# A change to a kernel

A Trainium2 kernel in Tile. Each change is traced through the code before it is run; then its result is given, and at the end why.

## The inputs

From the reference program:

~~~python
D_MODEL = 1024
BATCH = 1
SEQ = 256
DEPTH = 2
GRID_W = 64
CTX_LEN = 256
MLSTM_HEADS = 4
MLSTM_HEAD_DIM = D_MODEL // MLSTM_HEADS
D_MLSTM = MLSTM_HEADS * MLSTM_HEAD_DIM
MLSTM_CHUNK = 64
QK_CONV = 5
N_GATES = 2 * 2 * MLSTM_HEADS
FOURIER_GROUPS = 4
D_FOURIER = D_MODEL
FOURIER_GROUP_DIM = D_FOURIER // FOURIER_GROUPS
D_CONV = D_MODEL
DW_KERNEL = 31
D_FF = 2816
N_BRANCH = 3
D_BRANCH = D_MODEL
ALPHA = (2 * DEPTH) ** 0.25
BETA = (8 * DEPTH) ** -0.25
LN_EPS = 1e-5
IN_SIZES = (D_MLSTM, D_MLSTM, D_MLSTM, N_GATES, D_MLSTM, D_FOURIER, D_CONV, D_CONV, N_BRANCH * D_MODEL)
N_IN = sum(IN_SIZES)
N_QKVG = 3 * D_MLSTM + N_GATES
kernel_name = "hybrid_mlstm_fnet_conformer_prefix_dit"
_drawn_inputs = setup_inputs
def setup_inputs(seed: int = 0) -> dict:
    key = jax.random.key(seed)
    ks = jax.random.split(key, 24)
    nrm = lambda k, s: jax.random.normal(k, s, dtype=jnp.float32)
    i_bias = 0.1 * nrm(ks[10], (DEPTH, 2, 1, MLSTM_HEADS))
    f_bias = jnp.linspace(3.0, 6.0, MLSTM_HEADS, dtype=jnp.float32) + 0.1 * nrm(ks[11], (DEPTH, 2, 1, MLSTM_HEADS))
    return {
        "x": nrm(ks[0], (BATCH, SEQ, D_MODEL)),
        "c": nrm(ks[1], (BATCH, D_MODEL)),
        "ctx": nrm(ks[2], (BATCH, CTX_LEN, D_MODEL)),
        "c_ctx": nrm(ks[3], (D_MODEL,)),
        "w_ada": nrm(ks[4], (DEPTH, D_MODEL, 9 * D_MODEL)) * (0.5 * D_MODEL ** -0.5),
        "b_ada": 0.02 * nrm(ks[5], (DEPTH, 9 * D_MODEL)),
        "ln_g": 1.0 + 0.02 * nrm(ks[6], (DEPTH, 3, D_MODEL)),
        "ln_b": 0.02 * nrm(ks[7], (DEPTH, 3, D_MODEL)),
        "ffn_w1": nrm(ks[8], (DEPTH, 2, D_MODEL, D_FF)) * D_MODEL ** -0.5,
        "ffn_w3": nrm(ks[9], (DEPTH, 2, D_MODEL, D_FF)) * D_MODEL ** -0.5,
        "ffn_w2": nrm(ks[12], (DEPTH, 2, D_FF, D_MODEL)) * (D_FF ** -0.5 * BETA),
        "w_in": nrm(ks[13], (DEPTH, D_MODEL, N_IN)) * D_MODEL ** -0.5,
        "b_gates": jnp.concatenate([i_bias, f_bias], axis=2).reshape(DEPTH, N_GATES),
        "qk_conv_w": nrm(ks[14], (DEPTH, QK_CONV, 2 * D_MLSTM)) * QK_CONV ** -0.5,
        "mh_norm_g": 1.0 + 0.02 * nrm(ks[15], (DEPTH, D_MLSTM)),
        "dw_w": nrm(ks[16], (DEPTH, DW_KERNEL, D_CONV)) * DW_KERNEL ** -0.5,
        "dw_b": 0.02 * nrm(ks[17], (DEPTH, D_CONV)),
        "conv_norm_g": 1.0 + 0.02 * nrm(ks[18], (DEPTH, D_CONV)),
        "conv_norm_b": 0.02 * nrm(ks[19], (DEPTH, D_CONV)),
        "w_branch": nrm(ks[20], (DEPTH, N_BRANCH, D_BRANCH, D_MODEL)) * D_BRANCH ** -0.5,
        "w_out": nrm(ks[21], (DEPTH, D_MODEL, D_MODEL)) * (D_MODEL ** -0.5 * BETA),
    }
def setup_inputs(seed=0):
    import zlib
    import numpy as np
    out = dict(_drawn_inputs(seed))
    spreads = {}
    factors = {'ctx': 2.706,
     'c_ctx': 3.442,
     'b_ada': 5.534,
     'mh_norm_g': 49.999,
     'dw_b': 8.0,
     'conv_norm_g': 38.649,
     'conv_norm_b': 36.773}
    for name, (base, spread) in spreads.items():
        noise = np.random.default_rng([zlib.crc32(name.encode()), seed]).standard_normal(out[name].shape)
        drawn = base * np.exp(spread * noise) if base else spread * noise
        out[name] = jnp.asarray(drawn.astype(out[name].dtype))
    for name, factor in factors.items():
        out[name] = (out[name] * factor).astype(out[name].dtype)
    return out
~~~

## The kernel

This version passes the check below.

~~~python
import math
from contextlib import ExitStack
import numpy as np
import concourse.bass as bass
from concourse import mybir
F32 = mybir.dt.float32
F32R = mybir.dt.float32r
AF = mybir.ActivationFunctionType
ALU = mybir.AluOpType
PSUM = bass.MemoryType.PSUM
L = 2
P = 128
D = 1024
KT = 8
TX = 256
NH = 4
DH = 256
FF = 2816
FT = 22
GROUPS = [range(0, 6), range(6, 14), range(14, 22)]
QKC = 5
DWC = 31
ALPHA = (2 * L) ** 0.25
EPS = 1e-5
GRID_W = 64
C_ADA = 0
C_LNG = 72
C_LNB = 96
C_QK = 120
C_MH = 200
C_DW = 208
C_DWB = 456
C_CNG = 464
C_CNB = 472
C_BG = 480
NPC = 481
T_Q, T_K, T_O, T_F, T_CV, T_CG, T_MG = 0, 8, 16, 24, 32, 40, 48
NST = 72
XR = slice(0, TX)
CR = slice(TX, 2 * TX)
def hybrid_kernel(tc, x, ctx, pos, cc, wada, pcol, w1, w3, w2a, w2b, wst, wv, wg, wbr, wout, dft, idn, out):
    nc = tc.nc
    es = ExitStack()
    cst = es.enter_context(tc.tile_pool(name="cst", bufs=1))
    wp = es.enter_context(tc.tile_pool(name="wp", bufs=5))
    sp = es.enter_context(tc.tile_pool(name="sp", bufs=NSLOT))
    sm = es.enter_context(tc.tile_pool(name="sm", bufs=4))
    mmp = es.enter_context(tc.tile_pool(name="mmp", bufs=4, space=PSUM))
    atp = es.enter_context(tc.tile_pool(name="atp", bufs=4, space=PSUM))
    drp = es.enter_context(tc.tile_pool(name="drp", bufs=1, space=bass.MemoryType.DRAM))
    cnt = [0]
    def nm(s):
        cnt[0] += 1
        return f"{s}_{cnt[0]}"
    def slot(name, w=512, dt=F32):
        return sp.tile([P, 516], dt, tag="S", name=nm(name))[:, :w]
    def small(name, w):
        return sm.tile([P, w], F32, tag=f"{name}", name=nm(name))
    def bank(pool, name):
        return pool.tile([P, 512], F32, tag="ps", name=nm(name))
    act = nc.scalar.activation
    V = nc.vector
    PE = nc.tensor
    ident = cst.tile([P, P], F32, name="ident")
    nc.sync.dma_start(out=ident, in_=idn)
    sc = cst.tile([P, KT, 32], F32, name="sc")
    cct = cst.tile([P, KT, 2], F32, name="cct")
    nc.sync.dma_start(out=cct, in_=cc)
    pc = cst.tile([P, L, NPC], F32, name="pc")
    nc.sync.dma_start(out=pc, in_=pcol)
    onem = cst.tile([P, P], F32, name="onem")
    nc.gpsimd.memset(onem, 1.0 / D)
    ones = cst.tile([P, TX], F32, name="ones")
    nc.gpsimd.memset(ones, 1.0)
    mhalf = cst.tile([P, 8], F32, name="mhalf")
    nc.gpsimd.memset(mhalf, -0.5)
    nc.gpsimd.memset(sc, 0.0)
    act(sc[:, :, 0:2], cct, AF.Silu)
    RT = cst.tile([P, 512], F32, name="RT")
    RM = cst.tile([P, 512], F32, name="RM")
    me = cst.tile([P, 2], F32, name="me")
    nc.gpsimd.memset(RT, 0.0)
    nc.gpsimd.memset(RM, 0.0)
    nc.gpsimd.memset(me, 0.0)
    dfh = cst.tile([P, 2, 512], F32R, name="dfh")
    dfl = cst.tile([P, 2, 512], F32R, name="dfl")
    ada = [cst.tile([P, 9, 2, KT], F32, name=f"ada{l}") for l in range(L)]
    mod = [cst.tile([P, 3, 2, 2, KT], F32, name=f"mod{l}") for l in range(L)]
    lng = cst.tile([P, L, 2, 24], F32, name="lng")
    qkw = cst.tile([P, L, 80], F32, name="qkw")
    dww = cst.tile([P, L, 256], F32, name="dww")
    mhg = cst.tile([P, L, KT], F32, name="mhg")
    def col(l, c):
        return pc[:, l, c:c + 1]
    def prep_params():
        for l in range(L):
            V.tensor_scalar(lng[:, l, 0, :], pc[:, l, C_LNG:C_LNG + 24], ALPHA, None, op0=ALU.mult)
            V.tensor_scalar(lng[:, l, 1, :], pc[:, l, C_LNB:C_LNB + 24], ALPHA, None, op0=ALU.mult)
            V.tensor_copy(qkw[:, l, 0:40], pc[:, l, C_QK:C_QK + 40])
            V.tensor_scalar(qkw[:, l, 40:80], pc[:, l, C_QK + 40:C_QK + 80], DH ** -0.5, None, op0=ALU.mult)
            V.tensor_scalar(dww[:, l, 0:248], pc[:, l, C_DW:C_DW + 248], 0.5, None, op0=ALU.mult)
            V.tensor_scalar(mhg[:, l, :], pc[:, l, C_MH:C_MH + 8], 0.5, None, op0=ALU.mult)
    def prep_dft():
        for k in range(2):
            t = slot("dftr")
            nc.sync.dma_start(out=t, in_=dft[:, k, :])
            act(dfh[:, k, :], t, AF.Copy)
            V.tensor_tensor(dfl[:, k, :], t, dfh[:, k, :].bitcast(F32), op=ALU.subtract)
    queue = []
    busy = [False]
    def bg(n):
        if busy[0]:
            return
        busy[0] = True
        while n > 0 and queue:
            try:
                next(queue[0])
                n -= 1
            except StopIteration:
                queue.pop(0)
        busy[0] = False
    def flush():
        while queue:
            bg(1)
    rate = [0.0]
    debt = [0.0]
    def tick():
        debt[0] += rate[0]
        n = int(debt[0])
        debt[0] -= n
        bg(n)
    def wchunk(src, w=1024):
        tick()
        with tc.high_priority(offset=PRE):
            raw = wp.tile([P, 1024], F32, tag="raw", name=nm("raw"))[:, :w]
            nc.sync.dma_start(out=raw, in_=src)
            hi = wp.tile([P, 1024], F32R, tag="hi", name=nm("whi"))[:, :w]
            lo = wp.tile([P, 1024], F32R, tag="lo", name=nm("wlo"))[:, :w]
            act(hi, raw, AF.Copy)
            V.tensor_tensor(lo, raw, hi.bitcast(F32), op=ALU.subtract)
        return hi, lo
    def split_into(h, l, src):
        act(h, src, AF.Copy)
        V.tensor_tensor(l, src, h.bitcast(F32), op=ALU.subtract)
    def mm3(ps, W, X, ks, cs, first=True, last=True):
        n = len(ks)
        for i, kt in enumerate(ks):
            wh = W[0][:, i * P:(i + 1) * P]
            wl = W[1][:, i * P:(i + 1) * P]
            xh, xl = X[kt][0][:, cs], X[kt][1][:, cs]
            PE.matmul(ps, wh, xh, start=first and i == 0, stop=False)
            PE.matmul(ps, wh, xl, start=False, stop=False)
            PE.matmul(ps, wl, xh, start=False, stop=last and i == n - 1)
    def proj(tiles, X, nk, T, halves):
        parts = [XR, CR] if halves and T == 512 else [slice(0, T)]
        for r in parts:
            for ps, W, *x_only in tiles:
                if r == XR or not any(x_only):
                    mm3(ps[:, r], W, X, range(nk), r)
    def streams(T):
        return [(0, XR)] if T == TX else [(0, XR), (1, CR)]
    def ada_job(l, v):
        ps = bank(atp, "adaps")
        for kt in range(KT):
            raw = wp.tile([P, 1024], F32, tag="raw", name=nm("araw"))
            nc.sync.dma_start(out=raw, in_=wada[l, kt * P:(kt + 1) * P, v * D:(v + 1) * D])
            for j in range(4):
                PE.matmul(ps[32 * j:32 * j + 32, 0:256], sc[:, kt, :], raw[:, 256 * j:256 * j + 256],
                          start=kt == 0, stop=kt == KT - 1)
            yield
        rows = slot("adar", 256)
        act(rows, ps[:, 0:256], AF.Copy)
        pt = bank(atp, "adat")
        for hf in range(2):
            PE.transpose(pt[:, hf * P:(hf + 1) * P], rows[:, hf * P:(hf + 1) * P], ident)
        view = pt[:, 0:256].rearrange("p (hf j q) -> p j hf q", hf=2, j=4)
        for s in range(2):
            V.tensor_tensor(ada[l][:, v, s, :].rearrange("p (j hf) -> p j hf", hf=2), view[:, :, :, s],
                            pc[:, l, C_ADA + 8 * v:C_ADA + 8 * v + 8].rearrange("p (j hf) -> p j hf", hf=2),
                            op=ALU.add)
        sub, kind = divmod(v, 3)
        if kind == 2 and sub != 1:
            V.tensor_scalar(ada[l][:, v, :, :], ada[l][:, v, :, :], 0.5, None, op0=ALU.mult)
        if kind == 1:
            for s in range(2):
                sh, scl = ada[l][:, v - 1, s, :], ada[l][:, v, s, :]
                A, B = mod[l][:, sub, 0, s, :], mod[l][:, sub, 1, s, :]
                if l == 0 and sub == 0:
                    V.tensor_scalar(A, scl, 1.0, None, op0=ALU.add)
                    V.tensor_copy(B, sh)
                    continue
                pl, ps_ = (l, sub - 1) if sub else (l - 1, 2)
                g = pc[:, pl, C_LNG + 8 * ps_:C_LNG + 8 * ps_ + 8]
                b = pc[:, pl, C_LNB + 8 * ps_:C_LNB + 8 * ps_ + 8]
                V.scalar_tensor_tensor(A, scl, 1.0, g, op0=ALU.add, op1=ALU.mult)
                V.scalar_tensor_tensor(B, scl, 1.0, b, op0=ALU.add, op1=ALU.mult)
                V.tensor_tensor(B, B, sh, op=ALU.add)
        yield
    def modcol(l, sub, which, s, dt):
        return mod[l][:, sub, which, s, dt:dt + 1]
    def gatecol(l, sub, s, dt):
        return ada[l][:, 3 * sub + 2, s, dt:dt + 1]
    class Norm:
        def __init__(self):
            self.acc = {}
        def add(self, s, y):
            if s not in self.acc:
                a = self.acc[s] = slot("acc")
                act(a[:, 256:512], y, AF.Square)
                V.tensor_copy(a[:, 0:256], y)
                return
            a = self.acc[s]
            q = slot("sq", 256)
            act(q, y, AF.Square)
            V.tensor_tensor(a[:, 0:256], a[:, 0:256], y, op=ALU.add)
            V.tensor_tensor(a[:, 256:512], a[:, 256:512], q, op=ALU.add)
        def stats(self, s):
            ps = bank(atp, "lnps")
            PE.matmul(ps, onem, self.acc[s], start=True, stop=True)
            tr = slot("lnT")
            V.transpose(tr, ps)
            v = tr.rearrange("p (b j) -> p b j", j=32)
            red = small("lnred", 16)
            V.tensor_tensor(red[:, 0:8], v[:, 0:8, 0], v[:, 0:8, 0], op=ALU.mult)
            V.scalar_tensor_tensor(red[:, 8:16], v[:, 8:16, 0], EPS, red[:, 0:8], op0=ALU.add, op1=ALU.subtract)
            rr = small("lnrr", 16)
            nc.gpsimd.tensor_tensor(rr[:, 0:8], red[:, 8:16], mhalf, op=ALU.pow)
            V.scalar_tensor_tensor(rr[:, 8:16], v[:, 0:8, 0], -1.0, rr[:, 0:8], op0=ALU.mult, op1=ALU.mult)
            bc = slot("lnbc")
            V.transpose(bc.rearrange("p (b j) -> p b j", j=32), rr.unsqueeze(2).to_broadcast([P, 16, 32]))
            return bc
    def norm_tile(bc, y):
        V.tensor_tensor(y, y, bc[:, 0:256], op=ALU.mult)
        V.tensor_tensor(y, y, bc[:, 256:512], op=ALU.add)
    def new_operand(T):
        return [(slot("opH", T, F32R), slot("opL", T, F32R)) for _ in range(KT)]
    def modulate(src, U, dt, l, sub, s, r):
        u = slot("u", 256)
        act(u, src, AF.Identity, scale=modcol(l, sub, 0, s, dt), bias=modcol(l, sub, 1, s, dt))
        split_into(U[dt][0][:, r], U[dt][1][:, r], u)
    def ln_close(N, s, r, ys, l, j, nxt, U):
        with tc.high_priority(offset=HP):
            bc = N.stats(s)
        for dt in range(KT):
            y = ys[dt][:, r]
            norm_tile(bc, y)
            modulate(y, U, dt, nxt[0], nxt[1], s, r)
    later = []
    def rescale(ys, l, j, T):
        for dt in range(KT):
            y = ys[dt][:, 0:T]
            act(y, y, AF.Identity, scale=lng[:, l, 0, 8 * j + dt:8 * j + dt + 1],
                bias=lng[:, l, 1, 8 * j + dt:8 * j + dt + 1])
    def run_later():
        while later:
            later.pop(0)()
    def ln_output(N, ys, l, j):
        bc = N.stats(0)
        hs = []
        for dt in range(KT):
            y = ys[dt][:, XR]
            norm_tile(bc, y)
            act(y, y, AF.Identity, scale=col(l, C_LNG + 8 * j + dt), bias=col(l, C_LNB + 8 * j + dt))
            if dt % 4 == 3:
                for tt in range(2):
                    ps = bank(atp, "outps")
                    for i in range(4):
                        PE.transpose(ps[:, i * P:(i + 1) * P], ys[dt - 3 + i][:, tt * P:(tt + 1) * P], ident)
                    o = slot("outs")
                    act(o, ps, AF.Copy)
                    nc.sync.dma_start(out=out[tt * P:(tt + 1) * P, (dt - 3) * P:(dt + 1) * P], in_=o)
    def residual(ps, ys, dt, l, sub, s, r, psr):
        V.scalar_tensor_tensor(ys[dt][:, r], ps[:, psr], gatecol(l, sub, s, dt), ys[dt][:, r],
                               op0=ALU.mult, op1=ALU.add)
    def closing(srcs, ys, l, sub, T, get_chunk, X, ks, nxt, post):
        N = Norm()
        tail = TAIL if T == 512 else 0
        U = None
        for dt in range(KT - tail):
            ps = bank(mmp, "clo")
            mm3(ps[:, 0:T], get_chunk(dt), X, ks, slice(0, T))
            for s, r in streams(T):
                residual(ps, ys, dt, l, sub, s, r, r)
                N.add(s, ys[dt][:, r])
        if tail:
            W = {dt: get_chunk(dt) for dt in range(KT - tail, KT)}
            for s, r in streams(T):
                for dt in range(KT - tail, KT):
                    ps = bank(mmp, "clo")
                    mm3(ps[:, 0:256], W[dt], X, ks, r)
                    residual(ps, ys, dt, l, sub, s, r, slice(0, 256))
                    N.add(s, ys[dt][:, r])
        if nxt is None:
            ln_output(N, ys, l, sub)
            return None
        U = new_operand(T)
        for s, r in streams(T):
            ln_close(N, s, r, ys, l, sub, nxt, U)
        later.append(lambda: rescale(ys, l, sub, T))
        return U
    def ffn(l, i, X, ys, T, nxt):
        sub = 2 * i
        G = {}
        def gated(fts, halves=False):
            tiles = []
            for ft in fts:
                for w in (w1, w3):
                    tiles.append((bank(mmp, "ffps"), wchunk(w[l, i, ft])))
            proj(tiles, X, KT, T, halves)
            for n, ft in enumerate(fts):
                p1, p3 = tiles[2 * n][0], tiles[2 * n + 1][0]
                sg = slot("sg", T)
                act(sg, p1[:, 0:T], AF.Silu)
                V.tensor_tensor(sg, p3[:, 0:T], sg, op=ALU.mult)
                G[ft] = (slot("gh", T, F32R), slot("gl", T, F32R))
                split_into(G[ft][0], G[ft][1], sg)
        gated([0, 1], True)
        run_later()
        for ft in range(2, 7):
            gated([ft])
        for gi, grp in enumerate(GROUPS):
            def chunk(dt):
                if gi == 0:
                    return wchunk(w2a[l, i, dt], 768)
                return wchunk(w2b[l, i, gi - 1, dt])
            if gi == 2:
                U = closing(None, ys, l, sub, T, chunk, G, list(grp), nxt, None)
                break
            for dt in range(KT):
                ps = bank(mmp, "w2ps")
                mm3(ps[:, 0:T], chunk(dt), G, list(grp), slice(0, T))
                for s, r in streams(T):
                    residual(ps, ys, dt, l, sub, s, r, r)
            for ft in grp:
                del G[ft]
            for ft in range(grp[-1] + 2, min(grp[-1] + 10, FT)):
                gated([ft])
        return U
    def conv_taps(dst, src, wcols, n, T):
        dv = dst.rearrange("p (s t) -> p s t", t=TX)
        sv = src.rearrange("p (s t) -> p s t", t=TX)
        for j in range(n):
            o = j - n // 2
            if o == 0:
                continue
            a, b = max(0, -o), TX - max(0, o)
            V.scalar_tensor_tensor(dv[:, :, a:b], sv[:, :, a + o:b + o], wcols[:, j:j + 1], dv[:, :, a:b],
                                   op0=ALU.mult, op1=ALU.add)
            yield
    def mixer(l, X, ys, nxt):
        TQ = 512 if l == 0 else TX
        last = l == L - 1
        hs = drp.tile([KT, P, TQ], F32, name=f"hs{l}")
        cs = drp.tile([KT, P, TQ], F32, name=f"cs{l}")
        pg = bank(mmp, "gps")
        first = [(pg, wchunk(wg[l]))]
        early = {}
        for t in (T_K, T_K + 1, T_Q):
            early[t] = bank(mmp, "qk")
            first.append((early[t], wchunk(wst[l, t]), t == T_Q and last))
        proj(first, X, KT, 512, True)
        run_later()
        for dt in range(KT):
            nc.sync.dma_start(out=hs[dt], in_=ys[dt][:, 0:TQ])
        gs = slot("gs")
        act(gs, pg, AF.Identity, bias=col(l, C_BG))
        lf = slot("lf")
        mn = slot("mn")
        act(lf, gs, AF.Abs)
        act(lf, lf, AF.Exp, scale=-1.0)
        act(lf, lf, AF.Ln, bias=ones[:, 0:1])
        V.tensor_scalar(mn, gs, 0.0, None, op0=ALU.min)
        V.tensor_tensor(lf, mn, lf, op=ALU.subtract)
        RF = slot("RF")
        for s, r in ((1, CR), (0, XR)):
            for d in range(2):
                q = 64 * d
                def rev(ap):
                    return ap[:, ::-1] if d else ap
                V.tensor_tensor_scan(rev(RF[q:q + 4, r]), ones[q + 32:q + 36, :], rev(lf[q + 32:q + 36, r]), 0.0,
                                     op0=ALU.mult, op1=ALU.add)
                V.tensor_tensor(RT[q:q + 4, r], gs[q:q + 4, r], RF[q:q + 4, r], op=ALU.subtract)
                V.tensor_tensor_scan(rev(RM[q:q + 4, r]), rev(RT[q:q + 4, r]), rev(RT[q:q + 4, r]),
                                     0.0 if s else me[q:q + 4, 0:1], op0=ALU.max, op1=ALU.max)
                V.tensor_tensor(RT[q + 32:q + 36, r], RF[q:q + 4, r], RM[q:q + 4, r], op=ALU.add)
                if s:
                    e = r.start if d else r.stop - 1
                    V.tensor_tensor(me[q:q + 4, 0:1], RF[q:q + 4, e:e + 1], RM[q:q + 4, e:e + 1], op=ALU.add)
                    V.tensor_copy(me[q:q + 4, 1:2], RM[q:q + 4, e:e + 1])
        pt = bank(atp, "gt")
        for tt in range(4):
            PE.transpose(pt[:, tt * P:(tt + 1) * P], RT[:, tt * P:(tt + 1) * P], ident)
        pv = pt.rearrange("p (t d q) -> p t d q", t=4, d=2)
        acol = small("acol", 32).rearrange("p (t d h) -> p t d h", t=4, d=2)
        enm = small("enm", 32).rearrange("p (t d h) -> p t d h", t=4, d=2)
        V.tensor_copy(acol, pv[:, :, :, 0:4])
        act(enm, pv[:, :, :, 32:36], AF.Exp, scale=-1.0)
        E = small("E", 16)
        idv = ident.rearrange("p (d q) -> p d q", d=2)[:, :, 0:4]
        for n in range(2):
            V.tensor_scalar(E[:, 8 * n:8 * n + 8].rearrange("p (d h) -> p d h", d=2), idv, me[:, 1 - n:2 - n], None,
                            op0=ALU.mult)
        pe = bank(atp, "pe")
        PE.matmul(pe[:, 0:16], ones[:, 0:P], E, start=True, stop=True)
        mend = small("mend", 16)
        V.tensor_copy(mend, pe[:, 0:16])
        tokw = small("tokw", 16).rearrange("p (t d h) -> p t d h", t=2, d=2)
        mb = mend[:, 0:8].rearrange("p (d h) -> p d h", d=2)
        for t in range(2):
            V.tensor_tensor(tokw[:, t], acol[:, 2 + t], mb, op=ALU.subtract)
        act(tokw, tokw, AF.Exp)
        NC = Norm()
        def conv_job(dt):
            pcv = bank(mmp, "cv")
            proj([(pcv, wchunk(wst[l, T_CV + dt]))], X, KT, TQ, False)
            yield
            pcg = bank(mmp, "cg")
            proj([(pcg, wchunk(wst[l, T_CG + dt]))], X, KT, TQ, False)
            yield
            z = slot("cz", TQ)
            act(z, pcg[:, 0:TQ], AF.Tanh, scale=0.5)
            V.scalar_tensor_tensor(z, z, 1.0, pcv[:, 0:TQ], op0=ALU.add, op1=ALU.mult)
            y = slot("cy", TQ)
            wc = dww[:, l, 31 * dt:31 * dt + 31]
            act(y, z, AF.Identity, scale=wc[:, 15:16], bias=col(l, C_DWB + dt))
            for n, _ in enumerate(conv_taps(y, z, wc, DWC, TQ)):
                if n % 2:
                    yield
            for s, r in streams(TQ):
                NC.add(s, y[:, r])
            nc.sync.dma_start(out=cs[dt], in_=y)
            yield
        for dt in range(KT):
            queue.append(conv_job(dt))
        rate[0] = 136.0 / 60
        Ha = [slot("ha", TQ) for _ in range(KT)]
        Vt = {}
        def qk_tile(t, tile, T):
            if t + tile in early:
                ps = early.pop(t + tile)
            else:
                ps = bank(mmp, "qk")
                proj([(ps, wchunk(wst[l, t + tile]))], X, KT, T, False)
            o = slot("qk", T)
            w = qkw[:, l, 5 * (t + tile):5 * (t + tile) + 5]
            act(o, ps[:, 0:T], AF.Identity, scale=w[:, 2:3])
            for _ in conv_taps(o, ps[:, 0:T], w, QKC, T):
                pass
            return o
        def v_pair(hp):
            Ws = [wchunk(wv[l, hp, c]) for c in range(4)]
            for t0 in (0, 2):
                pss = [bank(mmp, "v") for _ in range(2)]
                for kt in range(KT):
                    wh, wl = (w[:, (kt % 2) * 512:(kt % 2) * 512 + 512] for w in Ws[kt // 2])
                    for ps, tt in zip(pss, (t0, t0 + 1)):
                        xh, xl = (a[:, tt * P:(tt + 1) * P] for a in X[kt])
                        PE.matmul(ps, xh, wh, start=kt == 0, stop=False)
                        PE.matmul(ps, xh, wl, start=False, stop=False)
                        PE.matmul(ps, xl, wh, start=False, stop=kt == KT - 1)
                for ps, tt in zip(pss, (t0, t0 + 1)):
                    v = slot("v", 516)
                    vv = v.rearrange("p (h e) -> p h e", h=2)
                    act(vv[:, :, 0:256], ps.rearrange("p (h e) -> p h e", h=2), AF.Copy)
                    V.tensor_scalar(vv[:, :, 256:258], vv[:, :, 0:2], 1.0, 1.0, op0=ALU.min, op1=ALU.max)
                    Vt[2 * hp, tt] = v[:, 0:257]
                    Vt[2 * hp + 1, tt] = v[:, 258:515]
        def states(h, kT):
            pk = bank(atp, "pk")
            for st in range(2):
                for kt in range(2):
                    PE.transpose(pk[:, st * 256 + kt * P:st * 256 + kt * P + P],
                                 kT[kt][:, TX + st * P:TX + (st + 1) * P], ident)
            ktok = slot("ktok")
            act(ktok, pk, AF.Copy)
            C = []
            for d in range(2):
                vw = slot("vw", 516)
                for st in range(2):
                    V.tensor_scalar(vw[:, st * 258:st * 258 + 257], Vt[h, 2 + st], tokw[:, st, d, h:h + 1], None,
                                    op0=ALU.mult)
                c = slot("C", 516)
                for kt in range(2):
                    ps = bank(atp, "cps")
                    for st in range(2):
                        PE.matmul(ps[:, 0:257], ktok[:, st * 256 + kt * P:st * 256 + kt * P + P],
                                  vw[:, st * 258:st * 258 + 257], start=st == 0, stop=st == 1)
                    act(c[:, kt * 258:kt * 258 + 257], ps[:, 0:257], AF.Copy)
                C.append(c)
            return C
        def attend(h, s, qT, kT, C, so):
            c0 = TX * s
            pS = bank(atp, "pS")
            for st in range(2):
                for kt in range(2):
                    PE.matmul(pS[:, st * 256:(st + 1) * 256], kT[kt][:, c0 + st * P:c0 + (st + 1) * P],
                              qT[kt][:, c0:c0 + 256], start=kt == 0, stop=kt == 1)
            lay = [[(0, 0, 256), (256, 128, 128)], [(0, 0, 128), (128, 0, 256)]]
            Pm, qW = [], []
            for d in range(2):
                pb = bank(atp, "pb")
                PE.matmul(pb[:, 0:256], ident[:, 64 * d + h:64 * d + h + 1].to_broadcast([P, P]), RM[:, c0:c0 + 256],
                          start=True, stop=True)
                pm = slot("pm", 384)
                for st, (c, t, n) in enumerate(lay[d]):
                    act(pm[:, c:c + n], pb[:, t:t + n], AF.Exp, scale=-1.0, bias=acol[:, 2 * s + st, d, h:h + 1])
                    dc = c + (st * P - t)
                    sgn = -1 if d else 1
                    nc.gpsimd.affine_select(pm[:, dc:dc + P], pm[:, dc:dc + P], pattern=[[sgn, P]],
                                            compare_op=ALU.is_ge, fill=0.0, base=0, channel_multiplier=-sgn)
                    V.tensor_tensor(pm[:, c:c + n], pS[:, st * 256 + t:st * 256 + t + n], pm[:, c:c + n], op=ALU.mult)
                Pm.append(pm)
                if s == 0:
                    w = slot("wd", 256)
                    act(w, pb[:, 0:256], AF.Exp, scale=-1.0, bias=mend[:, 8 + 4 * d + h:9 + 4 * d + h])
                    qw = slot("qw")
                    for kt in range(2):
                        V.tensor_tensor(qw[:, kt * 256:(kt + 1) * 256], qT[kt][:, 0:256], w, op=ALU.mult)
                    qW.append(qw)
            hh = slot("hh")
            for tt in range(2):
                ho = hh[:, tt * 256:(tt + 1) * 256]
                rc = small("rc", 2)
                for d in range(2):
                    pn = bank(atp, "pn")
                    terms = []
                    for st, (c, t, n) in enumerate(lay[d]):
                        if t <= tt * P < t + n:
                            cc_ = c + tt * P - t
                            terms.append((Pm[d][:, cc_:cc_ + P], Vt[h, 2 * s + st]))
                    if s == 0:
                        for kt in range(2):
                            terms.append((qW[d][:, kt * 256 + tt * P:kt * 256 + (tt + 1) * P],
                                          C[d][:, kt * 258:kt * 258 + 257]))
                    for n, (a, b) in enumerate(terms):
                        PE.matmul(pn[:, 0:257], a, b, start=n == 0, stop=n == len(terms) - 1)
                    act(rc[:, d:d + 1], pn[:, 256:257], AF.Abs)
                    V.tensor_scalar(rc[:, d:d + 1], rc[:, d:d + 1], enm[:, 2 * s + tt, d, h:h + 1], None, op0=ALU.max)
                    V.reciprocal(rc[:, d:d + 1], rc[:, d:d + 1])
                    if d == 0:
                        act(ho, pn[:, 0:256], AF.Copy, scale=rc[:, 0:1])
                    else:
                        V.scalar_tensor_tensor(ho, pn[:, 0:256], rc[:, 1:2], ho, op0=ALU.mult, op1=ALU.add)
                st6 = small("st6", 6)
                mv = small("mv", 2)
                V.bn_stats(st6, ho)
                V.bn_aggr(mv, st6)
                rs = small("rs", 2)
                V.tensor_scalar(rs[:, 0:1], mv[:, 1:2], EPS, None, op0=ALU.add)
                nc.gpsimd.tensor_tensor(rs[:, 1:2], rs[:, 0:1], mhalf[:, 0:1], op=ALU.pow)
                V.tensor_scalar(ho, ho, mv[:, 0:1], rs[:, 1:2], op0=ALU.subtract, op1=ALU.mult)
            pT = bank(atp, "pT")
            for vt in range(2):
                for tt in range(2):
                    PE.transpose(pT[:, vt * 256 + tt * P:vt * 256 + tt * P + P],
                                 hh[:, tt * 256 + vt * P:tt * 256 + vt * P + P], ident)
            for vt in range(2):
                V.tensor_tensor(Ha[2 * h + vt][:, c0:c0 + 256], pT[:, vt * 256:(vt + 1) * 256],
                                so[vt][:, c0:c0 + 256], op=ALU.mult)
        for h in range(NH):
            kT = [qk_tile(T_K, 2 * h + i, 512) for i in range(2)]
            if h % 2 == 0:
                v_pair(h // 2)
            qT = [qk_tile(T_Q, 2 * h + i, TQ) for i in range(2)]
            so = []
            for i in range(2):
                dt = 2 * h + i
                ps = bank(mmp, "o")
                proj([(ps, wchunk(wst[l, T_O + dt]))], X, KT, TQ, False)
                o = slot("so", TQ)
                act(o, ps[:, 0:TQ], AF.Tanh, scale=0.5)
                act(o, o, AF.Identity, scale=mhg[:, l, dt:dt + 1], bias=mhg[:, l, dt:dt + 1])
                so.append(o)
            C = states(h, kT)
            for s, r in reversed(streams(TQ)):
                attend(h, s, qT, kT, C, so)
        merged = [None] * KT
        def branch(b, H):
            for dt in range(KT):
                pm_ = bank(mmp, "mg")
                proj([(pm_, wchunk(wst[l, T_MG + 8 * b + dt]))], X, KT, TQ, False)
                th = slot("th", TQ)
                act(th, pm_[:, 0:TQ], AF.Tanh, scale=0.5)
                pb_ = bank(mmp, "br")
                proj([(pb_, wchunk(wbr[l, b, dt]))], H, KT, TQ, False)
                if b == 0:
                    merged[dt] = slot("mrg", TQ)
                    V.scalar_tensor_tensor(merged[dt], th, 1.0, pb_[:, 0:TQ], op0=ALU.add, op1=ALU.mult)
                else:
                    V.scalar_tensor_tensor(th, th, 1.0, pb_[:, 0:TQ], op0=ALU.add, op1=ALU.mult)
                    V.tensor_tensor(merged[dt], merged[dt], th, op=ALU.add)
        def operand_of(src):
            U = []
            for dt in range(KT):
                U.append((slot("opH", TQ, F32R), slot("opL", TQ, F32R)))
                split_into(U[dt][0], U[dt][1], src[dt])
            return U
        branch(0, operand_of(Ha))
        del Ha
        Hb = []
        for g in range(4):
            fT = []
            for i in range(2):
                ps = bank(mmp, "f")
                proj([(ps, wchunk(wst[l, T_F + 2 * g + i]))], X, KT, TQ, False)
                f = (slot("fh", TQ, F32R), slot("fl", TQ, F32R))
                split_into(f[0], f[1], ps[:, 0:TQ])
                fT.append(f)
            PQ = []
            for tt in range(TQ // P):
                ps = bank(atp, "pq")
                for ct in range(2):
                    fh, fl = (a[:, tt * P:(tt + 1) * P] for a in fT[ct])
                    PE.matmul(ps, fh, dfh[:, ct, :], start=ct == 0, stop=False)
                    PE.matmul(ps, fh, dfl[:, ct, :], start=False, stop=False)
                    PE.matmul(ps, fl, dfh[:, ct, :], start=False, stop=ct == 1)
                pq = (slot("pqh", 512, F32R), slot("pql", 512, F32R))
                act(pq[0][:, 0:256], ps[:, 0:256], AF.Copy)
                act(pq[0][:, 256:512], ps[:, 256:512], AF.Copy, scale=-1.0)
                V.tensor_tensor(pq[1][:, 0:256], ps[:, 0:256], pq[0][:, 0:256].bitcast(F32), op=ALU.subtract)
                V.scalar_tensor_tensor(pq[1][:, 256:512], ps[:, 256:512], -1.0, pq[0][:, 256:512].bitcast(F32),
                                       op0=ALU.mult, op1=ALU.subtract)
                PQ.append(pq)
            for jt in range(2):
                ps = bank(atp, "hb")
                for s, r in streams(TQ):
                    n = 0
                    for tt in range(2):
                        for part in range(2):
                            o = part * 256
                            ph, pl = (a[:, o + jt * P:o + jt * P + P] for a in PQ[2 * s + tt])
                            ch, cl = (a[:, tt, o:o + 256] for a in (dfh, dfl))
                            PE.matmul(ps[:, r], ph, ch, start=n == 0, stop=False)
                            PE.matmul(ps[:, r], ph, cl, start=False, stop=False)
                            PE.matmul(ps[:, r], pl, ch, start=False, stop=n == 3)
                            n += 1
                hb = (slot("opH", TQ, F32R), slot("opL", TQ, F32R))
                split_into(hb[0], hb[1], ps[:, 0:TQ])
                Hb.append(hb)
        branch(1, Hb)
        del Hb
        flush()
        rate[0] = 0.0
        bcs = [NC.stats(s) for s, r in streams(TQ)]
        Hc = []
        for dt in range(KT):
            y = slot("cn", TQ)
            nc.sync.dma_start(out=y, in_=cs[dt])
            for s, r in streams(TQ):
                norm_tile(bcs[s], y[:, r])
            act(y, y, AF.Silu, scale=col(l, C_CNG + dt), bias=col(l, C_CNB + dt))
            hc = (slot("opH", TQ, F32R), slot("opL", TQ, F32R))
            split_into(hc[0], hc[1], y)
            Hc.append(hc)
        branch(2, Hc)
        del Hc
        M = []
        ys = []
        for dt in range(KT):
            m = (slot("opH", TQ, F32R), slot("opL", TQ, F32R))
            act(m[0], merged[dt], AF.Copy, scale=0.5)
            V.scalar_tensor_tensor(m[1], merged[dt], 0.5, m[0].bitcast(F32), op0=ALU.mult, op1=ALU.subtract)
            M.append(m)
            merged[dt] = None
            y = slot("y", TQ)
            nc.sync.dma_start(out=y, in_=hs[dt])
            ys.append(y)
        U = closing(None, ys, l, 1, TQ, lambda dt: wchunk(wout[l, dt]), M, range(KT), nxt, None)
        return U, ys
    def run_now(job):
        for _ in job:
            pass
    run_now(ada_job(0, 0))
    run_now(ada_job(0, 1))
    prep_params()
    U = new_operand(512)
    ys = []
    for dt in range(KT):
        y = slot("y")
        nc.sync.dma_start(out=y[:, XR], in_=x[:, dt, :])
        nc.sync.dma_start(out=y[:, CR], in_=ctx[:, dt, :])
        p = slot("pos", 256)
        nc.sync.dma_start(out=p, in_=pos[:, dt, :])
        V.tensor_tensor(y[:, XR], y[:, XR], p, op=ALU.add)
        for s, r in streams(512):
            modulate(y[:, r], U, dt, 0, 0, s, r)
        act(y, y, AF.Copy, scale=ALPHA)
        ys.append(y)
    queue.extend(ada_job(0, v) for v in range(2, 9))
    rate[0] = 1.0
    U = ffn(0, 0, U, ys, 512, (0, 1))
    flush()
    rate[0] = 0.0
    prep_dft()
    U, ys = mixer(0, U, ys, (0, 2))
    queue.extend(ada_job(1, v) for v in range(9))
    rate[0] = 1.25
    U = ffn(0, 1, U, ys, 512, (1, 0))
    flush()
    U = ffn(1, 0, U, ys, 512, (1, 1))
    U, ys = mixer(1, U, ys, (1, 2))
    ffn(1, 1, U, ys, TX, None)
    es.close()
NSLOT = 54
PRE = 400
HP = 300
TAIL = 4
def _tiles(w, cols):
    *lead, K, M = w.shape
    n = len(lead)
    a = w.reshape(*lead, K // P, P, M // cols, cols)
    a = a.transpose(*range(n), n + 2, n + 1, n, n + 3)
    return np.ascontiguousarray(a).reshape(*lead, M // cols, P, K // P * cols)
def _cols(a):
    *lead, K = a.shape
    a = a.reshape(*lead, K // P, P)
    return np.moveaxis(a, -1, 0)
def _sincos(rows, cols, d):
    quarter = d // 4
    f = np.float32
    omega = f(1.0) / (f(10000.0) ** (np.arange(quarter, dtype=f) / f(quarter)))
    r = np.arange(rows, dtype=f)[:, None] * omega
    c = np.arange(cols, dtype=f)[:, None] * omega
    re = np.concatenate([np.sin(r), np.cos(r)], axis=-1)
    ce = np.concatenate([np.sin(c), np.cos(c)], axis=-1)
    emb = np.concatenate([np.broadcast_to(re[:, None, :], (rows, cols, d // 2)),
                          np.broadcast_to(ce[None, :, :], (rows, cols, d // 2))], axis=-1)
    return emb.reshape(rows * cols, d).astype(f)
def _feature_major(a):
    return np.ascontiguousarray(a.T.reshape(KT, P, -1).transpose(1, 0, 2))
def layout(i):
    i = {k: np.asarray(v) for k, v in i.items()}
    a = {}
    a["x"] = _feature_major(i["x"][0])
    a["ctx"] = _feature_major(i["ctx"][0])
    a["pos"] = _feature_major(_sincos(TX // GRID_W, GRID_W, D))
    a["cc"] = np.ascontiguousarray(np.stack([_cols(i["c"][0]), _cols(i["c_ctx"])], axis=-1))
    a["wada"] = np.ascontiguousarray(i["w_ada"])
    pc = np.zeros((P, L, NPC), np.float32)
    pc[:, :, C_ADA:C_ADA + 72] = _cols(i["b_ada"])
    pc[:, :, C_LNG:C_LNG + 24] = _cols(i["ln_g"]).reshape(P, L, 24)
    pc[:, :, C_LNB:C_LNB + 24] = _cols(i["ln_b"]).reshape(P, L, 24)
    pc[:, :, C_QK:C_QK + 80] = _cols(i["qk_conv_w"]).transpose(0, 1, 3, 2).reshape(P, L, 80)
    pc[:, :, C_MH:C_MH + 8] = _cols(i["mh_norm_g"])
    pc[:, :, C_DW:C_DW + 248] = _cols(i["dw_w"]).transpose(0, 1, 3, 2).reshape(P, L, 248)
    pc[:, :, C_DWB:C_DWB + 8] = _cols(i["dw_b"])
    pc[:, :, C_CNG:C_CNG + 8] = _cols(i["conv_norm_g"])
    pc[:, :, C_CNB:C_CNB + 8] = _cols(i["conv_norm_b"])
    g = np.zeros((L, D, P), np.float32)
    for n in range(4):
        pc[32 * n:32 * n + 4, :, C_BG] = i["b_gates"][:, 4 * n:4 * n + 4].T
        g[:, :, 32 * n:32 * n + 4] = i["w_in"][:, :, 3 * D + 4 * n:3 * D + 4 * n + 4]
    a["pcol"] = pc
    a["w1"] = _tiles(i["ffn_w1"], P)
    a["w3"] = _tiles(i["ffn_w3"], P)
    w2 = i["ffn_w2"]
    a["w2a"] = _tiles(w2[:, :, 0:6 * P], P)
    a["w2b"] = np.ascontiguousarray(_tiles(w2[:, :, 6 * P:].reshape(L, 2, 2, 8 * P, D), P))
    w_in = i["w_in"]
    o = 3 * D + 16
    keep = [w_in[:, :, 0:2 * D], w_in[:, :, o:]]
    a["wst"] = np.concatenate([_tiles(w, P) for w in keep], axis=1)
    v = w_in[:, :, 2 * D:3 * D].reshape(L, 4, 2, P, 2, 512)
    a["wv"] = np.ascontiguousarray(v.transpose(0, 4, 1, 3, 2, 5)).reshape(L, 2, 4, P, 1024)
    a["wg"] = _tiles(g, P)[:, 0]
    a["wbr"] = _tiles(i["w_branch"], P)
    a["wout"] = _tiles(i["w_out"], P)
    n = np.arange(TX)
    ang = 2 * math.pi * ((n[:, None] * n[None, :]) % TX) / TX
    tab = np.concatenate([np.cos(ang), np.sin(ang)], axis=1) / 16.0
    a["dft"] = np.ascontiguousarray(tab.astype(np.float32).reshape(2, P, 512).transpose(1, 0, 2))
    a["idn"] = np.eye(P, dtype=np.float32)
    return {k: np.ascontiguousarray(v) for k, v in a.items()}
NAMES = ["x", "ctx", "pos", "cc", "wada", "pcol", "w1", "w3", "w2a", "w2b", "wst", "wv", "wg", "wbr", "wout", "dft",
         "idn"]
def kernel(**inputs):
    import concourse.bacc as bacc
    from concourse.bass_utils import run_bass_kernel_spmd
    from concourse.tile import TileContext
    arrays = {f"in_{k}_dram": v for k, v in layout(inputs).items()}
    nc = bacc.Bacc("TRN2", target_bir_lowering=False, num_devices=1)
    aps = []
    for k in NAMES:
        v = arrays[f"in_{k}_dram"]
        aps.append(nc.dram_tensor(f"in_{k}_dram", v.shape, mybir.dt.from_np(v.dtype), kind="ExternalInput").ap())
    o = nc.dram_tensor("out_0_dram", (TX, D), F32, kind="ExternalOutput").ap()
    with TileContext(nc) as tc:
        hybrid_kernel(tc, *aps, o)
    r = run_bass_kernel_spmd(nc, [arrays], core_ids=[0])
    return r.results[0]["out_0_dram"].reshape(1, TX, D)
~~~

## The check

Each version is built for the chip and then run in the instruction-level simulator with its race detector on. The run must end, and the outputs must be finite and agree with the reference within bounds. A version can fail by a data race, a semaphore race, a deadlock, NaN or inf, wrong values, a read of memory that it has not written, or a refusal by the build. The simulator fills memory that was never written with NaN and refuses most reads of bytes that still belong to an earlier tile. Tile gives a tile its slot at its first write; tiles of one tag take their slots in the order in which the code first writes them, while other ready work may be reordered; a deadlock over slots is found when the kernel is built. The race detector takes semaphore waits and drains, with what follows from them, as order. Queue order serves between TensorE's matmuls and transposes, except in the row-tile case below; on another engine it does not order a compute instruction's write after an earlier compute instruction's read, whatever the distance. It also counts as data races, when nothing orders them, two engines on one PSUM bank and 32-partition quadrant, reads included; two matmuls from different row tiles of one tiling mode into one bank and quadrant; and two Pool instructions in which different Q7 cores both read or both write the same 16 partitions, the cores being counted from each operand's start partition. A wait on an engine's compute instruction covers its earlier compute instructions. Most reads of SBUF or PSUM bytes last written under another tensor's name are refused, padding included.

## Change 1, to the kernel above

~~~diff
--- before.py
+++ after.py
@@ -42,8 +42,8 @@
     nc = tc.nc
     es = ExitStack()
     cst = es.enter_context(tc.tile_pool(name="cst", bufs=1))
-    wp = es.enter_context(tc.tile_pool(name="wp", bufs=5))
-    sp = es.enter_context(tc.tile_pool(name="sp", bufs=NSLOT))
+    wp = es.enter_context(tc.tile_pool(name="wp", bufs=4))
+    sp = es.enter_context(tc.tile_pool(name="sp", bufs=1))
     sm = es.enter_context(tc.tile_pool(name="sm", bufs=4))
     mmp = es.enter_context(tc.tile_pool(name="mmp", bufs=4, space=PSUM))
     atp = es.enter_context(tc.tile_pool(name="atp", bufs=4, space=PSUM))
@@ -53,7 +53,11 @@
         cnt[0] += 1
         return f"{s}_{cnt[0]}"
     def slot(name, w=512, dt=F32):
-        return sp.tile([P, 516], dt, tag="S", name=nm(name))[:, :w]
+        return sp.tile([P, 516], dt, tag="S", bufs=NS, name=nm(name))[:, :w]
+    def aslot(name, w=512, dt=F32):
+        return sp.tile([P, 516], dt, tag="A", bufs=NA, name=nm(name))[:, :w]
+    def own(name, bufs, w=512, full=512):
+        return sp.tile([P, full], F32, tag=name, bufs=bufs, name=nm(name))[:, :w]
     def small(name, w):
         return sm.tile([P, w], F32, tag=f"{name}", name=nm(name))
     def bank(pool, name):
@@ -102,7 +106,7 @@
             V.tensor_scalar(mhg[:, l, :], pc[:, l, C_MH:C_MH + 8], 0.5, None, op0=ALU.mult)
     def prep_dft():
         for k in range(2):
-            t = slot("dftr")
+            t = aslot("dftr")
             nc.sync.dma_start(out=t, in_=dft[:, k, :])
             act(dfh[:, k, :], t, AF.Copy)
             V.tensor_tensor(dfl[:, k, :], t, dfh[:, k, :].bitcast(F32), op=ALU.subtract)
@@ -168,7 +172,7 @@
                 PE.matmul(ps[32 * j:32 * j + 32, 0:256], sc[:, kt, :], raw[:, 256 * j:256 * j + 256],
                           start=kt == 0, stop=kt == KT - 1)
             yield
-        rows = slot("adar", 256)
+        rows = own("lnT", 2, 256)
         act(rows, ps[:, 0:256], AF.Copy)
         pt = bank(atp, "adat")
         for hf in range(2):
@@ -205,19 +209,19 @@
             self.acc = {}
         def add(self, s, y):
             if s not in self.acc:
-                a = self.acc[s] = slot("acc")
+                a = self.acc[s] = own("acc", 3)
                 act(a[:, 256:512], y, AF.Square)
                 V.tensor_copy(a[:, 0:256], y)
                 return
             a = self.acc[s]
-            q = slot("sq", 256)
+            q = own("sq", 2, 256, 256)
             act(q, y, AF.Square)
             V.tensor_tensor(a[:, 0:256], a[:, 0:256], y, op=ALU.add)
             V.tensor_tensor(a[:, 256:512], a[:, 256:512], q, op=ALU.add)
         def stats(self, s):
             ps = bank(atp, "lnps")
             PE.matmul(ps, onem, self.acc[s], start=True, stop=True)
-            tr = slot("lnT")
+            tr = own("lnT", 2)
             V.transpose(tr, ps)
             v = tr.rearrange("p (b j) -> p b j", j=32)
             red = small("lnred", 16)
@@ -226,7 +230,7 @@
             rr = small("lnrr", 16)
             nc.gpsimd.tensor_tensor(rr[:, 0:8], red[:, 8:16], mhalf, op=ALU.pow)
             V.scalar_tensor_tensor(rr[:, 8:16], v[:, 0:8, 0], -1.0, rr[:, 0:8], op0=ALU.mult, op1=ALU.mult)
-            bc = slot("lnbc")
+            bc = own("lnbc", 2)
             V.transpose(bc.rearrange("p (b j) -> p b j", j=32), rr.unsqueeze(2).to_broadcast([P, 16, 32]))
             return bc
     def norm_tile(bc, y):
@@ -235,12 +239,10 @@
     def new_operand(T):
         return [(slot("opH", T, F32R), slot("opL", T, F32R)) for _ in range(KT)]
     def modulate(src, U, dt, l, sub, s, r):
-        u = slot("u", 256)
+        u = own("u", 3, 256, 256)
         act(u, src, AF.Identity, scale=modcol(l, sub, 0, s, dt), bias=modcol(l, sub, 1, s, dt))
         split_into(U[dt][0][:, r], U[dt][1][:, r], u)
-    def ln_close(N, s, r, ys, l, j, nxt, U):
-        with tc.high_priority(offset=HP):
-            bc = N.stats(s)
+    def ln_close(bc, s, r, ys, nxt, U):
         for dt in range(KT):
             y = ys[dt][:, r]
             norm_tile(bc, y)
@@ -266,7 +268,7 @@
                     ps = bank(atp, "outps")
                     for i in range(4):
                         PE.transpose(ps[:, i * P:(i + 1) * P], ys[dt - 3 + i][:, tt * P:(tt + 1) * P], ident)
-                    o = slot("outs")
+                    o = aslot("outs")
                     act(o, ps, AF.Copy)
                     nc.sync.dma_start(out=out[tt * P:(tt + 1) * P, (dt - 3) * P:(dt + 1) * P], in_=o)
     def residual(ps, ys, dt, l, sub, s, r, psr):
@@ -282,6 +284,7 @@
             for s, r in streams(T):
                 residual(ps, ys, dt, l, sub, s, r, r)
                 N.add(s, ys[dt][:, r])
+        bcs = {}
         if tail:
             W = {dt: get_chunk(dt) for dt in range(KT - tail, KT)}
             for s, r in streams(T):
@@ -290,12 +293,13 @@
                     mm3(ps[:, 0:256], W[dt], X, ks, r)
                     residual(ps, ys, dt, l, sub, s, r, slice(0, 256))
                     N.add(s, ys[dt][:, r])
+                bcs[s] = N.stats(s)
         if nxt is None:
             ln_output(N, ys, l, sub)
             return None
         U = new_operand(T)
         for s, r in streams(T):
-            ln_close(N, s, r, ys, l, sub, nxt, U)
+            ln_close(bcs[s] if s in bcs else N.stats(s), s, r, ys, nxt, U)
         later.append(lambda: rescale(ys, l, sub, T))
         return U
     def ffn(l, i, X, ys, T, nxt):
@@ -309,10 +313,10 @@
             proj(tiles, X, KT, T, halves)
             for n, ft in enumerate(fts):
                 p1, p3 = tiles[2 * n][0], tiles[2 * n + 1][0]
-                sg = slot("sg", T)
+                sg = aslot("sg", T)
                 act(sg, p1[:, 0:T], AF.Silu)
                 V.tensor_tensor(sg, p3[:, 0:T], sg, op=ALU.mult)
-                G[ft] = (slot("gh", T, F32R), slot("gl", T, F32R))
+                G[ft] = (aslot("gh", T, F32R), slot("gl", T, F32R))
                 split_into(G[ft][0], G[ft][1], sg)
         gated([0, 1], True)
         run_later()
@@ -362,16 +366,16 @@
         run_later()
         for dt in range(KT):
             nc.sync.dma_start(out=hs[dt], in_=ys[dt][:, 0:TQ])
-        gs = slot("gs")
+        gs = aslot("gs")
         act(gs, pg, AF.Identity, bias=col(l, C_BG))
-        lf = slot("lf")
-        mn = slot("mn")
+        lf = aslot("lf")
+        mn = aslot("mn")
         act(lf, gs, AF.Abs)
         act(lf, lf, AF.Exp, scale=-1.0)
         act(lf, lf, AF.Ln, bias=ones[:, 0:1])
         V.tensor_scalar(mn, gs, 0.0, None, op0=ALU.min)
         V.tensor_tensor(lf, mn, lf, op=ALU.subtract)
-        RF = slot("RF")
+        RF = aslot("RF")
         for s, r in ((1, CR), (0, XR)):
             for d in range(2):
                 q = 64 * d
@@ -417,10 +421,10 @@
             pcg = bank(mmp, "cg")
             proj([(pcg, wchunk(wst[l, T_CG + dt]))], X, KT, TQ, False)
             yield
-            z = slot("cz", TQ)
+            z = own("cz", 1, TQ)
             act(z, pcg[:, 0:TQ], AF.Tanh, scale=0.5)
             V.scalar_tensor_tensor(z, z, 1.0, pcv[:, 0:TQ], op0=ALU.add, op1=ALU.mult)
-            y = slot("cy", TQ)
+            y = own("cy", 2, TQ)
             wc = dww[:, l, 31 * dt:31 * dt + 31]
             act(y, z, AF.Identity, scale=wc[:, 15:16], bias=col(l, C_DWB + dt))
             for n, _ in enumerate(conv_taps(y, z, wc, DWC, TQ)):
@@ -471,15 +475,15 @@
                 for kt in range(2):
                     PE.transpose(pk[:, st * 256 + kt * P:st * 256 + kt * P + P],
                                  kT[kt][:, TX + st * P:TX + (st + 1) * P], ident)
-            ktok = slot("ktok")
+            ktok = aslot("ktok")
             act(ktok, pk, AF.Copy)
             C = []
             for d in range(2):
-                vw = slot("vw", 516)
+                vw = aslot("vw", 516)
                 for st in range(2):
                     V.tensor_scalar(vw[:, st * 258:st * 258 + 257], Vt[h, 2 + st], tokw[:, st, d, h:h + 1], None,
                                     op0=ALU.mult)
-                c = slot("C", 516)
+                c = aslot("C", 516)
                 for kt in range(2):
                     ps = bank(atp, "cps")
                     for st in range(2):
@@ -501,7 +505,7 @@
                 pb = bank(atp, "pb")
                 PE.matmul(pb[:, 0:256], ident[:, 64 * d + h:64 * d + h + 1].to_broadcast([P, P]), RM[:, c0:c0 + 256],
                           start=True, stop=True)
-                pm = slot("pm", 384)
+                pm = aslot("pm", 384)
                 for st, (c, t, n) in enumerate(lay[d]):
                     act(pm[:, c:c + n], pb[:, t:t + n], AF.Exp, scale=-1.0, bias=acol[:, 2 * s + st, d, h:h + 1])
                     dc = c + (st * P - t)
@@ -511,13 +515,13 @@
                     V.tensor_tensor(pm[:, c:c + n], pS[:, st * 256 + t:st * 256 + t + n], pm[:, c:c + n], op=ALU.mult)
                 Pm.append(pm)
                 if s == 0:
-                    w = slot("wd", 256)
+                    w = aslot("wd", 256)
                     act(w, pb[:, 0:256], AF.Exp, scale=-1.0, bias=mend[:, 8 + 4 * d + h:9 + 4 * d + h])
-                    qw = slot("qw")
+                    qw = aslot("qw")
                     for kt in range(2):
                         V.tensor_tensor(qw[:, kt * 256:(kt + 1) * 256], qT[kt][:, 0:256], w, op=ALU.mult)
                     qW.append(qw)
-            hh = slot("hh")
+            hh = aslot("hh")
             for tt in range(2):
                 ho = hh[:, tt * 256:(tt + 1) * 256]
                 rc = small("rc", 2)
@@ -579,7 +583,7 @@
             for dt in range(KT):
                 pm_ = bank(mmp, "mg")
                 proj([(pm_, wchunk(wst[l, T_MG + 8 * b + dt]))], X, KT, TQ, False)
-                th = slot("th", TQ)
+                th = aslot("th", TQ)
                 act(th, pm_[:, 0:TQ], AF.Tanh, scale=0.5)
                 pb_ = bank(mmp, "br")
                 proj([(pb_, wchunk(wbr[l, b, dt]))], H, KT, TQ, False)
@@ -603,7 +607,7 @@
             for i in range(2):
                 ps = bank(mmp, "f")
                 proj([(ps, wchunk(wst[l, T_F + 2 * g + i]))], X, KT, TQ, False)
-                f = (slot("fh", TQ, F32R), slot("fl", TQ, F32R))
+                f = (aslot("fh", TQ, F32R), aslot("fl", TQ, F32R))
                 split_into(f[0], f[1], ps[:, 0:TQ])
                 fT.append(f)
             PQ = []
@@ -614,7 +618,7 @@
                     PE.matmul(ps, fh, dfh[:, ct, :], start=ct == 0, stop=False)
                     PE.matmul(ps, fh, dfl[:, ct, :], start=False, stop=False)
                     PE.matmul(ps, fl, dfh[:, ct, :], start=False, stop=ct == 1)
-                pq = (slot("pqh", 512, F32R), slot("pql", 512, F32R))
+                pq = (aslot("pqh", 512, F32R), aslot("pql", 512, F32R))
                 act(pq[0][:, 0:256], ps[:, 0:256], AF.Copy)
                 act(pq[0][:, 256:512], ps[:, 256:512], AF.Copy, scale=-1.0)
                 V.tensor_tensor(pq[1][:, 0:256], ps[:, 0:256], pq[0][:, 0:256].bitcast(F32), op=ALU.subtract)
@@ -644,7 +648,7 @@
         bcs = [NC.stats(s) for s, r in streams(TQ)]
         Hc = []
         for dt in range(KT):
-            y = slot("cn", TQ)
+            y = aslot("cn", TQ)
             nc.sync.dma_start(out=y, in_=cs[dt])
             for s, r in streams(TQ):
                 norm_tile(bcs[s], y[:, r])
@@ -679,7 +683,7 @@
         y = slot("y")
         nc.sync.dma_start(out=y[:, XR], in_=x[:, dt, :])
         nc.sync.dma_start(out=y[:, CR], in_=ctx[:, dt, :])
-        p = slot("pos", 256)
+        p = own("sq", 2, 256, 256)
         nc.sync.dma_start(out=p, in_=pos[:, dt, :])
         V.tensor_tensor(y[:, XR], y[:, XR], p, op=ALU.add)
         for s, r in streams(512):
@@ -701,7 +705,8 @@
     U, ys = mixer(1, U, ys, (1, 2))
     ffn(1, 1, U, ys, TX, None)
     es.close()
-NSLOT = 54
+NS = 38
+NA = 14
 PRE = 400
 HP = 300
 TAIL = 4
~~~

### Trace

1. Hunks in order.
- Pools: `wp` bufs 5→4 (tags raw, hi, lo); `sp` default bufs 1, with per-tag bufs.
- `slot` keeps tag S with NS=38. New `aslot` uses tag A with NA=14. New `own` makes one tag per name.
- `prep_dft`: dftr→A. `ada_job`: rows→lnT(2).
- `Norm`: acc(3), sq(2, 256 wide), lnT(2), lnbc(2). `modulate`: u(3, 256 wide).
- `ln_close` receives `bc`, and its high-priority block goes. outs→A.
- `closing`: `bcs[s] = N.stats(s)` is added inside the tail loop.
- `ffn`: sg and gh→A; gl stays S.
- `mixer`: gs, lf, mn, RF, ktok, vw, C, pm, wd, qw, hh, th, fh, fl, pqh, pql, cn→A; cz(1); cy(2).
- Start: pos→sq(2). NSLOT=54 becomes NS=38, NA=14.

2. Space per partition.
- Old: sp 54×2064=111456 and wp 5×3×4096=61440, total 172896.
- New: S+A 52×2064=107328; acc 6144; sq 2048; lnT 4096; lnbc 4096; u 3072; cz 2048; cy 4096. That gives sp 132928. With wp 49152 the total is 182080, a growth of 9184.
- cst: ident 512, sc 1024, cct 64, pc 3848, onem 512, ones 1024, mhalf 32, RT and RM 4096, me 8, dfh and dfl 8192, ada 1152, mod 768, lng 384, qkw 640, dww 2048, mhg 64. Sum 24368.
- sm: 4×(64+64+128+128+64+64+64+8+24+8+8)=2496.
- Total 208944 before padding. The Trainium skill, "SBUF — State Buffer", gives about 208 KiB usable, so the margin is about 3,900.
- If each slot rounds to 32 B, the 516-wide slots add 52×16=832 and small tiles a few hundred more. It fits with about 3 KiB spare.

3. Operand legality. The changed tiles keep their dtypes, shapes and engines, and the added `N.stats(s)` repeats existing instructions on SBUF and PSUM operands. Each `own` tile is written before it is read: `act(rows, ...)`, `V.transpose(tr, ps)`, the DMA into `p`. Nothing new is illegal.

4. `wp` with 4 slots: is any group of more than four chunks needed together?
- `gated([0, 1], True)` holds 4 chunks over both halves.
- `first` holds pg plus three, so 4. `v_pair` holds 4 `Ws`. The tail holds TAIL=4.
- A `tick()` between the `v_pair` chunks can insert a `conv_job` chunk. In `v_pair`, `tick` runs before each allocation, so a conv chunk may take a hi slot between Ws[0] and Ws[3]. Its readers are its own matmuls, issued at once and needing only X and a bank, so the slot returns and Ws[3] takes it. Four slots suffice.

5. Tag S in `ffn`, T=512.
- Live throughout: X 16 and ys 8, so 24.
- gl 0..6 gives 31. After group 0 (0..5) is consumed, gl6 stays and `range(7, 15)` adds 7..14, giving 24+9=33.
- After group 1 (6..13), gl14 stays and 15..21 are added. X dies after ft 21.
- In `closing`: ys 8 + gl 8 + U 16 = 32, within 38.

6. Tag A in `ffn`. gh peaks at 9 (6..14) plus one sg, so 10 of 14. This closes.

7. Small tags.
- acc: `NC` holds 2 during the mixer, and its last read is `bcs = [NC.stats(s) ...]`, before `closing` makes its 2. Three slots are enough.
- lnbc: two `bcs` are live, released after `ln_close`. The mixer's pair is released after the Hc loop, before the next pair is written.
- lnT: rows is read by two transposes and tr by the reductions just below it.
- cz(1): z's last reader is a tap of its own job, and jobs run one at a time. cy ends at `N.add` and the DMA to `cs`. sq and u are short-lived. No cycle forms here.

8. Moved `N.stats(s)`. It follows the last `N.add(s, ...)` of stream s, so acc[s] holds all 8 dt. For T=256 `tail` is 0 and `N.stats(0)` runs in the call argument, or in `ln_output`. Every `nxt is None` call has T=256, so no stats are doubled. The removed priority block carried no wait. Values are unchanged.

9. Tag A in attention, s=0: C 2, pm 2, wd 1 at a time, qw 2, hh 1, about 8. In the Fourier loop: fT 4 plus PQ 4×2=8 makes 12, and fT dies after the last pq matmul. Both are under 14.

10. Tag S in the mixer head loop.
- ys die after the `hs` DMAs. X is 16. Ha tiles get slots only at first write, in `attend`.
- At h=3: X 16, Ha 0..5 6, kT 2, v 4, qT 2, so 2 gives 32, and Ha 6,7 gives 34.
- Does first-write order matter, since Ha is created early? Order follows the code's writes, so Ha[2h] comes in `attend`. No cycle results.

11. `branch(0, operand_of(Ha))`. Start: X 16 + Ha 8 = 24. Each dt adds 2 and then frees Ha[dt] after `split_into`.
- dt=0: 26 then 25. dt=3: 29 then 28. dt=7: 33 then 32.
- Inside the branch, H (16) is read by every `proj([(pb_, ...)], H, KT, TQ, False)` for dt 0..7, and X (16) is read again in later branches. Both stay live.
- `merged[dt] = slot("mrg", TQ)` is still tag S and lives until the M loop. dt=0 gives 33, dt=3 gives 36, dt=5 gives 38.

12. Can merged[6], the 39th tile, get a slot?
- X is not freed until `branch(2, Hc)`, and merged[0..5] not until M.
- H[kt] frees after its last read, in the dt=7 br projection. That projection does not read merged[6], so the question is whether it can run while the write of merged[6] is pending.
- mmp has 4 banks. pb_6 is held by the blocked write. pm_7 is freed by `act(th, ...)`, whose th has an A slot. pb_7 needs another bank, and conv jobs hold at most pcv and pcg briefly.
- The weight for dt=7 needs `V.tensor_tensor(lo, ...)` on VectorE. Ready work may be reordered, so it may be placed ahead of the slot-less write.
- On that schedule the br_7 matmuls finish, H frees, and merged[6] and merged[7] obtain slots. This point alone is therefore not a certain deadlock.

13. Fourier phase. Live: X 16 + merged 8 = 24. Hb adds 2 S tiles per jt, 16 in all, reaching 40.
- Hb index 0 gives 26, index 3 gives 32, index 6 gives 38. Index 7 (g=3, jt=1) needs slot 39 for `act(h, src, AF.Copy)` into its opH.
- Hb 0..6 free only after `branch(1, Hb)`, and each `pb_` projection there reads all kt 0..7, including Hb[7].
- merged frees at the M loop, after branch(1) adds into it. X frees after `T_MG + 8 * b + dt` with b=2.
- Could all the X readers run ahead? The eight b=1 and eight b=2 gate projections each leave a th in tag A, 16 in all. Each th is held until its pb_, which needs Hb[7] or comes later. A has 14 slots. The cn tiles lie between them in A order, and their split needs S slots, so cn0 stays held as well.
- The chunks block earlier still. `wbr[l, 1, dt]` takes a hi slot that frees only after a matmul on Hb[7], and it alternates with the gate chunks in 4 slots. After four such chunks no later gate weight can be written.
- X therefore stays live and no S slot is ever released. Demand is 40 against NS=38.

14. Remaining places. `branch(2, Hc)` has the same 16+8+16=40 in S. The M loop and final `closing` need M 16 + ys 8 + U 16 = 40, though M frees after the tail matmuls. Layer 1 uses the same slot counts.

15. Weighing. The cycle of step 13 holds on every schedule: Hb[7] waits for an S slot, and every holder waits, directly or through wp, on Hb[7]. Space fits by about 3 KiB, so a refusal for space is possible but ranks lower. The forecast is a slot deadlock, found when the kernel is built.

Verdict before the run: it deadlocks (chance of passing: 4 in 100).

### Result

The version deadlocked.

~~~text
DeadlockException: Deadlock detected!
Tile opH_1237_7570 (needed by I-7572, InstActivation from kernel.py::147) is waiting for a slot of tag 'S' of pool 'sp' (bufs=38); all of that tag's slots are held by mrg_1012_6082, mrg_1032_6221, mrg_1044_6300, mrg_1054_6376, mrg_1064_6452, mrg_1084_6591, mrg_1096_6670, mrg_1106_6746, opH_1132_6903, opH_1135_6932, opH_1172_7158, opH_1175_7187, opH_1204_7353, opH_1207_7382, opH_1234_7541, opH_516_3320, opH_518_3322, opH_520_3324, opH_522_3326, opH_524_3328, opH_526_3330, opH_528_3332, opH_530_3334, opL_1133_6904, opL_1136_6933, opL_1173_7159, opL_1176_7188, opL_1205_7354, opL_1208_7383, opL_12 [cut]
Tile whi_1289_7951 (needed by I-7953, InstActivation from kernel.py::143) is waiting for a slot of tag 'hi' of pool 'wp' (bufs=4); all of that tag's slots are held by whi_1246_7620, whi_1265_7759, whi_1276_7838, whi_1285_7914.
Tile raw_1308_8098 (needed by I-8099, InstDMACopy from kernel.py::140) is waiting for a slot of tag 'raw' of pool 'wp' (bufs=4); all of that tag's slots are held by raw_1288_7949, raw_1293_7988, raw_1299_8032, raw_1304_8065.
If the tiles on a line above must be live at the same time, raise bufs= for their tag or give some of them another tag.
  line 792, in kernel: with TileContext(nc) as tc:
~~~

## Trying a fix

Step 13 found it: opH_1237 is the opH of Hb[7], refused at bufs=38. The eight mrg tiles, seven earlier Hb opH and eight X opH match it; the opL list is cut. S needs 40, while tag A needs at most 12 of NA=14, so two slots can move without space.

~~~diff
--- before.py
+++ after.py
@@ -706,6 +706,6 @@
     ffn(1, 1, U, ys, TX, None)
     es.close()
-NS = 38
-NA = 14
+NS = 40
+NA = 12
 PRE = 400
 HP = 300
~~~

X 16, merged 8 and each 16-tile operand fit 40 S slots exactly, as do M, ys and U in closing. Tag A then covers the Fourier loop even if all its tiles were live together: fT 4 plus PQ 8 makes 12; ffn needs 10 and attention about 8. The sum stays 52 slots, so space is unchanged, near 210 KB padded. A miscounted A tile, the four wp slots or a space refusal are the remaining risks, judged modest. Chance of passing: 85 in 100.

The patched version passed the check.

The run confirms that 40 S slots and 12 A slots order without deadlock and that the unchanged total of 52 still fits; it did not run on a chip. It does not show that 39 would fail, or how much SBUF is left. The patch cures the fault and keeps the tag split. It gives up two A slots, and by the counted peaks tag S has no spare. No other place needs mending.

## Why change 1 failed

The tiles of a tag that must be live together cannot exceed its `bufs`. The rule comes from the message and the code: every `proj([(pb_, wchunk(wbr[l, b, dt]))], H, KT, TQ, False)` reads the whole operand, so all eight pairs must be written before one is freed. Before the change the same 40 tiles drew on one tag with `NSLOT = 54`, where the short-lived tiles' slots were also open to them.

On a chip. The build stops while the instructions are being ordered, so no program exists and nothing reaches a chip.

The trace in hindsight. Step 13 decided it, and the run of change 1 bears it out.

Step 12 rested on a guess about reordering. The message settles it, since all eight mrg tiles hold slots. Step 2 estimated the padding. The patched version keeps 52 S and A slots, so its total is still 208944 bytes before padding, and it builds, so space was not the fault. It also shows that step 9's count of 12 fits `NA = 12`.

The 40 tiles of `branch(2, Hc)` in step 14 were not run alone. With 38 slots they would have fallen short as well; the patched version covers them with exactly 40.

To carry over. When one shared tag is split into several with smaller `bufs`, count for each tag the tiles that must be live together at every phase. Include operand sets that one matmul group reads whole and accumulators that outlive the phase.
